# A change to a kernel

A Trainium2 kernel in Tile. Each change is traced through the code before it is run; then its result is given, and at the end why.

## The inputs

From the reference program:

~~~python
D_MODEL = 1024
BATCH = 1
SEQ = 512
DEPTH = 1
CHUNK = 64
Q_BLOCK = 128
MEM_LEN = 256
MIX_WIDTH = D_MODEL
FOX_WIDTH = MIX_WIDTH // 2
FOX_HEAD_DIM = 64
FOX_HEADS = FOX_WIDTH // FOX_HEAD_DIM
GLA_WIDTH = MIX_WIDTH - FOX_WIDTH
GLA_HEADS = 4
GLA_VALUE_DIM = GLA_WIDTH // GLA_HEADS
GLA_KEY_DIM = GLA_VALUE_DIM // 2
GLA_KEY_WIDTH = GLA_HEADS * GLA_KEY_DIM
GLA_GATE_RANK = 16
GLA_TAU = 16.0
XATTN_HEADS = 4
XATTN_HEAD_DIM = D_MODEL // XATTN_HEADS
D_FF = 4 * D_MODEL
EPS = 1e-6
IN_SIZES = (FOX_WIDTH, FOX_WIDTH, FOX_WIDTH, FOX_HEADS,
            GLA_KEY_WIDTH, GLA_KEY_WIDTH, GLA_WIDTH, GLA_GATE_RANK, GLA_WIDTH)
IN_WIDTH = sum(IN_SIZES)
DEPTH_2 = 2
N_A_LAYERS = DEPTH_2 // 2
N_B_LAYERS = DEPTH_2 - N_A_LAYERS
CONV_WIDTH = 31
HEAD_DIM = 64
N_HEADS = D_MODEL // HEAD_DIM
N_KV_HEADS = N_HEADS // 4
GROUP = N_HEADS // N_KV_HEADS
WINDOW = 128
BLOCK = 128
N_BUCKETS = 32
MAX_DISTANCE = 128
D_FF_2 = -(-8 * D_MODEL // (3 * 256)) * 256
NEG_INF = -1e30
def setup_inputs(seed=0):
    out = dict(first_inputs(seed))
    for name, value in second_inputs(seed + 1).items():
        if name != "x":
            out[name + "_2"] = value
    return out
def setup_inputs(seed=0):
    import zlib
    import numpy as np
    out = dict(_drawn_inputs(seed))
    spreads = {}
    factors = {'fox_b_f': 2.769,
     'fox_q_norm_g': 8.0,
     'fox_k_norm_g': 8.0,
     'gla_b_gate': 8.0,
     'gla_out_norm_g': 6.251,
     'norm_xattn_g': 8.0,
     'norm_mem_g': 8.0,
     'xattn_q_norm_g': 8.0,
     'xattn_k_norm_g': 8.0,
     'norm_mlp_g': 3.053,
     'conv_b_pw1_2': 49.09,
     'conv_b_dw_2': 27.128,
     'conv_ln_b_2': 53.76,
     'conv_b_pw2_2': 33.712,
     'norm_kv_2': 28.008,
     'sinks_2': 32.184,
     'norm_ffn_2': 8.0,
     'conv_ln_g_2': 8.0,
     'rel_bias_2': 3.026}
    for name, (base, spread) in spreads.items():
        noise = np.random.default_rng([zlib.crc32(name.encode()), seed]).standard_normal(out[name].shape)
        drawn = base * np.exp(spread * noise) if base else spread * noise
        out[name] = __import__('jax').numpy.asarray(drawn.astype(out[name].dtype))
    for name, factor in factors.items():
        out[name] = (out[name] * factor).astype(out[name].dtype)
    return out
~~~

## The kernel

This version passes the check below. Parts that the changes do not touch are left out, as marked.

~~~python
import math
from contextlib import ExitStack
import numpy as np
import concourse.bass as bass
import concourse.tile as tile
from concourse import bass_utils, mybir
from concourse._compat import with_exitstack
F32 = mybir.dt.float32
F32R = mybir.dt.float32r
BF16 = mybir.dt.bfloat16
I32 = mybir.dt.int32
U8 = mybir.dt.uint8
# ... lines 13 to 17 left out
P = 128
D = 1024
S = 512
NT = D // P
# ... lines 22 to 27 left out
TAPS = 31
PAD = TAPS - 1
FQ, FK, FV, FF, GQ, GK, GV, GLR, GR = 0, 512, 1024, 1536, 1544, 1800, 2056, 2568, 2584
COLS = {}
_n = 0
for _name, _w in [
    ("g_mix", 8), ("g_xat", 8), ("g_mem", 8), ("g_mlp", 8), ("g_mix0", 8), ("g_mix1", 8),
    ("g_ffn0", 8), ("g_ffn1", 8), ("g_kv", 8), ("g_fin", 8), ("b_pw1", 16), ("b_dw", 8),
    ("ln_g", 8), ("ln_b", 8), ("b_pw2", 8), ("b_gate", 2), ("g_gla", 4), ("g_fq", 1),
    ("g_fk", 1), ("g_xq", 2), ("g_xk", 2), ("b_f", 1), ("sinks", 16), ("w_dw", 8 * TAPS),
    ("rel", 16), ("w_g2", 256),
]:
    COLS[_name] = (_n, _w)
    _n += _w
NCOL = _n
PAIRS = [(t, 4 + t) for t in range(4)] + [(8 + t, 12 + t) for t in range(4)]
HPERM = [h for pair in PAIRS for h in pair]
FBLK = [8, 7, 7]
PHASED = [4, 5, 6, 7]
# ... lines 47 to 52 stand in the diff
    ratio = np.log(np.maximum(d, 1).astype(np.float32) / np.float32(max_exact)) / np.float32(
        math.log(128 / max_exact))
    large = max_exact + (ratio.astype(np.float32) * np.float32(16)).astype(np.int32)
    b = np.where(d < max_exact, d, np.minimum(large, 31))
    oh = np.zeros((P, 384), np.float32)
    for dd in range(128):
        oh[b[dd], 255 - dd] = 1.0
    neg = np.full((P, 384), NEG, np.float32)
    neg[:, 128:256] = 0.0
    return oh, neg
def shape_constants():
    ident = np.eye(P, dtype=np.float32)
    ones = np.ones((P, P), np.float32)
    q = np.arange(P)
    causal = np.where(q[None, :] <= q[:, None], 0.0, NEG).astype(np.float32)
    glam = ((q[:, None] // 64 == q[None, :] // 64) & (q[:, None] <= q[None, :])).astype(np.float32)
    reset = np.ones((P, S), np.float32)
    reset[:, ::64] = 0.0
# ... lines 71 to 77 left out
    return np.concatenate([ident, ones, causal, glam, reset, sel, oh, neg], axis=1)
KC = {"ident": (0, 128), "ones": (128, 128), "causal": (256, 128), "glam": (384, 128),
      "reset": (512, 512), "sel": (1024, 8), "oh": (1032, 384), "neg": (1416, 384)}
PHASES = ["mix", "xattn", "mlp", "conv", "ffn0", "band", "ffn1"]
def weight_plan(phases):
    r = lambda a, n: list(range(a, a + n))
    fm = lambda w, cols, r0=0, nk=8: ("fm", w, r0, nk, cols)
    tm = lambda w, c0: [("tm", w, 0, 4, r(c0, 512)), ("tm", w, 512, 4, r(c0, 512))]
    plan = []
    for ph in phases:
        if ph == "mix":
            first = r(FF, 8) + [-1] * 24 + r(GLR, 16) + [-1] * 80
            cols = first + r(GK, 256) + r(GQ, 256) + r(GR, 512) + [-1] * 128
            plan += [fm("w_in", cols[i * 256:(i + 1) * 256]) for i in range(5)]
# ... lines 92 to 96 left out
        elif ph == "xattn":
            plan += [fm("xattn_wq", r(i * 256, 256)) for i in range(4)]
            plan += [fm("xattn_wo", r(i * 256, 256)) for i in range(4)]
        elif ph == "mlp":
# ... lines 101 to 103 left out
        elif ph == "conv":
            plan += [fm("conv_w_pw1_2", r(i * 128, 128) + r(D + i * 128, 128)) for i in range(8)]
            plan += [fm("conv_w_pw2_2", r(i * 256, 256)) for i in range(4)]
        elif ph in ("ffn0", "ffn1"):
            l = int(ph[-1])
            f = 0
            for n in FBLK:
                for j in range(f, f + n):
                    plan.append(fm(("ffn_w_up_2", l), r(j * 128, 128) + r(DFF2 + j * 128, 128)))
                plan += [fm(("ffn_w_down_2", l), r(i * 256, 256), f * P, n) for i in range(4)]
                f += n
        elif ph == "band":
# ... lines 116 to 120 left out
def pack_weights(inp, plan):
# ... lines 122 to 132 left out
    for u, (kind, w, r0, nk, cols) in enumerate(plan):
        a = get(w)
        a = a[qr] if kind == "fmperm" else a[r0:r0 + nk * P]
        c = np.array(cols)
# ... lines 137 to 140 left out
def pack_cols(inp):
# ... lines 142 to 159 left out
    put("b_dw", fmv(A("conv_b_dw_2")))
# ... lines 161 to 177 left out
def matrix_order():
    out = [(t, g, m) for t in PHASED for g in range(4) for m in range(NMAT)]
    return out + [(t, k) for t in sorted(CUT) for k in range(CUT[t][0])]
def pack_matrices(inp):
# ... lines 182 to 184 left out
    for n, key in enumerate(order):
        a = out[n // 16, :, n % 16, :]
        if len(key) == 2:
            i = np.arange(P)
            a[i, i] = w[key[1], key[0] * P:(key[0] + 1) * P]
            continue
# ... lines 191 to 198 left out
def drive(main, filler):
    due = 0.0
    for want in main:
        due += want
        while due > 0:
            step = next(filler, None)
# ... lines 205 to 209 left out
def drain(filler):
    for _ in filler:
        pass
class Builder:
    def __init__(self, ctx, tc, phases, xT, memT, wst, cst, kst, mat, out):
# ... lines 215 to 223 left out
        self.tp = pool("tmp", 10)
# ... lines 225 to 229 left out
        self.raw, self.spl = {}, {}
        self.n = 0
    def nm(self, s):
        self.n += 1
        return f"{s}_{self.n}"
    def tmp(self, shape=None, dt=F32, name="t"):
        return self.tp.tile(shape or [P, S], dt, tag="t2k", name=self.nm(name))
    def small(self, shape, dt=F32, name="s"):
        return self.sp.tile(shape, dt, tag="small", name=self.nm(name), bufs=24)
    def bank(self, name="ps"):
        return self.pp.tile([P, S], F32, tag="ps", name=self.nm(name))
    def act_quad(self, name, halves=(0, 1)):
        a = {}
        for h in halves:
            for part in "HL":
                t = self.ap_.tile([P, 4, S], F32R, tag="a8", name=self.nm(name + part))
                a["q" + part, h] = t
                for k in range(4):
                    a[part, 4 * h + k] = t[:, k, :]
        return a
    @staticmethod
    def kt(a, part, k):
        return a[part, k]
    def col(self, name, i=0, n=1):
        o, w = COLS[name]
        return self.cst[:, o + i:o + i + n]
    def usize(self, u):
        kind, w, r0, nk, cols = self.plan[u]
        return nk, len(cols)
# ... lines 259 to 264 left out
        t = self.wp.tile([P, 2048], F32, tag="raw", name=self.nm("raw"))
        self.nc.sync.dma_start(out=t[:, :n], in_=self.wst[u, :, :n])
        self.raw[u] = t
        self.u_loaded += 1
    def open_unit(self):
        u = self.u_split
        nk, c = self.usize(u)
        H = self.wp.tile([P, 2048], F32R, tag="wH", name=self.nm("wH"))
        L = self.wp.tile([P, 2048], F32R, tag="wL", name=self.nm("wL"))
        view = lambda t: t[:, :nk * c].rearrange("p (k c) -> p k c", c=c)
        self.spl[u] = (view(H), view(L), nk)
        self.u_split += 1
        return H, L
    def split_cols(self, raw, H, L, s):
        self.nc.scalar.copy(H[:, s], raw[:, s])
        self.nc.vector.tensor_tensor(L[:, s], raw[:, s], H[:, s].bitcast(F32), ALU.subtract)
# ... lines 281 to 283 left out
    def split_high(self):
# ... lines 285 to 291 left out
        raw = self.raw.pop(u)
        H, L = self.open_unit()
        n = nk * c
        self.nc.scalar.copy(H[:, :n], raw[:, :n])
        self.low = lambda: self.nc.vector.tensor_tensor(L[:, :n], raw[:, :n], H[:, :n].bitcast(F32), ALU.subtract)
# ... lines 297 to 299 left out
    def unit(self, ahead=True):
        u = self.u_used
        while self.u_split <= u:
            self.split()
        self.u_used += 1
        while self.u_loaded <= u + 2 and self.u_loaded < len(self.plan):
            self.load()
        if ahead and self.u_split <= u + 1:
            self.split()
        return self.spl.pop(u)
# ... lines 310 to 314 left out
    def fm_steps(self, ps, W, ct, x, ks, first, last, n=S):
        H, L, nk = W
        cs = slice(ct * P, (ct + 1) * P)
        for k in ks:
            self.mm3(ps[:, :n], H[:, k, cs], L[:, k, cs], self.kt(x, "H", k)[:, :n],
                     self.kt(x, "L", k)[:, :n], k == first, k == last)
            yield 0.65
    def fm_gen(self, W, ct, x, done):
        nk = W[2]
        ps = self.bank("mm")
        yield from self.fm_steps(ps, W, ct, x, range(nk), 0, nk - 1)
        done(ps)
    def fm(self, W, ct, x):
        out = []
        drain(self.fm_gen(W, ct, x, out.append))
        return out[0]
    def tm_gen(self, x, nb, evac):
        banks = [self.bank("mm") for _ in range(nb)]
        for half in range(2):
            H, L, nk = self.unit()
# ... lines 335 to 343 left out
    def kouter(self, x, prepare):
        W = []
        ps = [self.bank("mm") for _ in range(4)]
        for k in range(4):
            prepare(k)
            if not W:
                W = [self.unit(), self.unit()] if self.u_used else self.first_units(2)
            for c in range(4):
                drain(self.fm_steps(ps[c], W[c // 2], c % 2, x, [k], 0, 7))
        for k in range(4, 8):
            prepare(k)
        return ps, lambda c: drain(self.fm_steps(ps[c], W[c // 2], c % 2, x, range(4, 8), 0, 7))
    def newton(self, v, n, out=None):
        nc = self.nc
        y = out if out is not None else self.small([P, n])
        i = self.small([P, n], I32)
        t = self.small([P, n])
        nc.vector.tensor_scalar(i, v.bitcast(I32), 1, None, ALU.arith_shift_right)
        nc.vector.tensor_scalar(y.bitcast(I32), i, -1, 0x5F3759DF, ALU.mult, ALU.add)
        for _ in range(3):
            nc.vector.tensor_tensor(t, y, y, ALU.mult)
            nc.vector.scalar_tensor_tensor(t, t, -0.5, v, ALU.mult, ALU.mult)
            nc.vector.scalar_tensor_tensor(y, t, 1.5, y, ALU.add, ALU.mult)
        return y
    def ssq_add(self, tiles_seen, src, n=S, eng=None):
        nc = self.nc
        if tiles_seen == 0:
            self.ssq = self.sp.tile([P, S], F32, tag="ssq", name=self.nm("ssq"), bufs=2)
            nc.scalar.activation(self.ssq[:, :n], src, AF.Square)
        else:
            q = self.tmp(name="sq")
            nc.scalar.activation(q[:, :n], src, AF.Square)
            (eng or nc.gpsimd).tensor_tensor(self.ssq[:, :n], self.ssq[:, :n], q[:, :n], ALU.add)
    def token_sums(self, src, n=S):
        nb = n // P
        ps = self.bank()
        for j in range(nb):
            self.nc.tensor.matmul(ps[:, j:j + 1], lhsT=src[:, j * P:(j + 1) * P], rhs=self.ones[:, 0:1],
                                  start=True, stop=True)
        return ps[:, :nb]
    def rms_col(self, n=S):
        nc = self.nc
        nb = n // P
        s = self.token_sums(self.ssq, n)
        v = self.small([P, nb])
        nc.vector.tensor_scalar(v, s, 1.0 / D, EPS, ALU.mult, ALU.add)
# ... lines 390 to 392 left out
    def diagonal(self, r, nb):
        dg = self.tmp([P, nb, P], name="dg")
# ... lines 395 to 397 left out
    def spread_ps(self, dg, nb):
        ps = self.bank()
        self.nc.tensor.matmul(ps[:, :nb * P], lhsT=self.ones, rhs=dg.rearrange("p a b -> p (a b)"), start=True,
# ... lines 401 to 409 left out
    def split_gain(self, x, k, src, gcol, n=S):
        H, L = self.kt(x, "H", k)[:, :n], self.kt(x, "L", k)[:, :n]
        self.nc.scalar.activation(H, src, AF.Copy, scale=gcol)
        self.nc.vector.scalar_tensor_tensor(L, src, gcol, H.bitcast(F32), ALU.mult, ALU.subtract)
    def split_ap(self, H, L, src):
        self.nc.scalar.copy(H, src)
        self.nc.vector.tensor_tensor(L, src, H.bitcast(F32), ALU.subtract)
    def split_plain(self, x, k, src):
        self.split_ap(x["H", k], x["L", k], src)
    def add_h(self, t, ps, bias=None):
        nc = self.nc
        if bias is None:
            nc.vector.tensor_tensor(self.h[:, t, :], ps, self.h[:, t, :], ALU.add)
        else:
            nc.vector.scalar_tensor_tensor(self.h[:, t, :], ps, bias, self.h[:, t, :], ALU.add, ALU.add)
    def finish_h(self, t):
        if t == 0 and self.gnext:
            self.x = self.act_quad("x")
        if self.gnext:
            self.split_gain(self.x, t, self.h[:, t, :], self.col(self.gnext, t))
            self.ssq_add(t, self.h[:, t, :])
        elif self.phases[-1] == "ffn1":
            self.ssq_add(t, self.h[:, t, :], eng=self.nc.vector)
            self.nc.scalar.activation(self.h[:, t, :], self.h[:, t, :], AF.Copy, scale=self.col("g_fin", t))
    def first_units(self, n):
        us = []
        for u in range(n):
            us.append(self.spl.pop(u))
            self.u_used += 1
        return us
    def build(self):
# ... lines 441 to 443 left out
        cols = COLS["w_g2"][0]
        self.cst = self.cp.tile([P, cols], F32, name="cst")
        self.kst = self.cp.tile([P, 256], F32, name="kst")
        self.h = self.hp.tile([P, NT, S], F32, name="h")
        self.ident = self.kst[:, 0:128]
        self.ones = self.kst[:, 128:256]
# ... lines 450 to 452 left out
        for u in range(2):
            raws.append(self.wp.tile([P, 2048], F32, tag="raw", name=self.nm("raw")))
        self.u_loaded = 2
        for k in range(0, NT, 2):
# ... lines 457 to 463 left out
        nc.scalar.dma_start(out=self.cst[:, o:], in_=self.cst_d[:, o:cols])
# ... lines 465 to 467 left out
        def prepare(k):
            if k in self.prepared:
                return
            self.prepared.add(k)
# ... lines 472 to 500 left out
    def project(self, y, bias=None, early=None):
        tiles = {}
# ... lines 503 to 512 left out
        def rest(done_ks):
# ... lines 514 to 526 left out
        self.nc.scalar.activation(o, ps, AF.Copy, scale=r)
# ... lines 528 to 553 left out
        nc.scalar.activation(a, a, AF.Exp, scale=-1.0)
# ... lines 555 to 558 left out
    def ph_mix(self, ph):
# ... lines 560 to 607 left out
        pre, rest = self.project(y)
# ... lines 609 to 613 left out
        for _ in range(12):
# ... lines 615 to 620 left out
    def fox(self, qk, fv, sel, chl, idb, cab, y):
# ... lines 622 to 624 left out
        def scores(i):
# ... lines 626 to 628 left out
            rs, cs = slice(j * 64, j * 64 + 64), slice(j * 64, j * 64 + 40)
# ... lines 630 to 666 left out
    def gla_front(self, pool, chl, E):
# ... lines 668 to 676 left out
        W = {}
# ... lines 678 to 708 left out
        for t in range(2):
# ... lines 710 to 713 left out
            bc.append(pool.tile([P, S], F32, name=f"bc{t}"))
# ... lines 715 to 719 left out
        for t in range(2):
# ... lines 721 to 731 left out
            dl = self.tmp([P, 8, 64], name="dl")
            nc.gpsimd.tensor_tensor(dl, bv[:, :, 63:64].to_broadcast([P, 8, 64]), bv, ALU.subtract)
            nc.scalar.activation(dl, dl, AF.Exp, scale=1.0 / 16)
            k2 = dl.rearrange("p c s -> p (c s)")
            nc.vector.tensor_tensor(k2, gk, k2, ALU.mult)
            nc.scalar.activation(dec[:, t, :], bv[:, :, 63], AF.Exp, scale=1.0 / 16)
            k2s.append(k2)
        sg = T([P, 4, S], "sg")
        for t in range(4):
# ... lines 741 to 745 left out
            zz = self.tmp(name="zz")
            nc.vector.tensor_tensor(zz, ps, rb, ALU.mult)
            nc.scalar.activation(sg[:, t, :], zz, AF.Silu)
        gv = self.ap_.tile([P, 4, S], F32, tag="a8", name="gv")
        drain(self.tm_gen(x, 4, lambda b, ps: nc.scalar.activation(gv[:, b, :], ps, AF.Copy, scale=r[:, b:b + 1])))
        E.update(r=r, kd=kd, qd=qd, k2t=k2t, dec=dec, sg=sg, gv=gv)
    def gla_back(self, pool, gm, E):
# ... lines 753 to 758 left out
        def scores(bp, j):
# ... lines 760 to 762 left out
            ps = self.bank().rearrange("p (a t c) -> p a t c", a=2, t=2)
# ... lines 764 to 769 left out
        def state(c):
            b, rs = c // 2, slice((c % 2) * 64, (c % 2) * 64 + 64)
            ps = self.bank()
# ... lines 773 to 775 left out
            for t in range(2):
                for j in range(2):
# ... lines 778 to 781 left out
                    else:
                        nc.vector.scalar_tensor_tensor(sprev[hs, t, c + 1, :], sprev[hs, t, c, :],
                                                       dec[hs, t, c:c + 1], src, ALU.mult, ALU.add)
# ... lines 785 to 789 left out
        on = []
        for bp in range(2):
            oo = [self.tmp([P, 2, 2, P], name="oo") for _ in range(2)]
            for j in range(2):
                rs = slice(j * 64, j * 64 + 64)
                ps = self.bank().rearrange("p (a t c) -> p a t c", a=2, t=2)
# ... lines 796 to 813 left out
        for h in range(4):
            ps = self.bank()
            for b in range(4):
                nc.tensor.transpose(ps[:, b * P:(b + 1) * P], on[b][:, h * P:(h + 1) * P], self.ident)
            t = self.tmp(name="yt")
            nc.vector.scalar_tensor_tensor(t, ps, self.col("g_gla", h), sg[:, h, :], ALU.mult, ALU.mult)
            self.split_plain(y, 4 + h, t)
            yield 1.0
    def softmax(self, ps, n):
        nc = self.nc
        m, s = self.small([P, 1]), self.small([P, 1])
        nc.vector.reduce_max(m, ps, axis=AX.X, negate=True)
        p = self.tmp(name="p")
# ... lines 827 to 830 left out
    def memory_kv(self):
        nc = self.nc
        keep = self.ssq
        raw = []
        for i in range(4):
            t = self.tmp([P, 2, M], name="mem")
            nc.scalar.dma_start(out=t, in_=self.memT[:, 2 * i:2 * i + 2, :])
            raw.append(t)
        mx = {}
        for part in "HL":
            t = self.ap_.tile([P, 8, M], F32R, tag="a8", name=self.nm("mx"))
            for k in range(8):
                mx[part, k] = t[:, k, :]
        for k in range(8):
            src = raw[k // 2][:, k % 2, :]
            self.split_gain(mx, k, src, self.col("g_mem", k), M)
            self.ssq_add(k, src, M)
        gqk = self.px.tile([P, 2], F32, name="gqk")
        nc.vector.tensor_tensor(gqk, self.col("g_xq", 0, 2), self.col("g_xk", 0, 2), ALU.mult)
# ... lines 850 to 853 left out
        def put(rows):
            def ev(b, ps):
                if rm[0] is None:
                    rm[0] = self.rms_col(M)
                rows.append(self.tm_rows(ps, rm[0][:, b:b + 1]))
            return ev
        rows = [[], []]
        def turn(g):
            for b in range(2):
                ps = self.transposes(rows[g][b])
                for j in range(2):
                    nc.scalar.activation(kx[:, 4 * g + j:4 * g + 4:2, b * P:(b + 1) * P], ps[:, j::2, :], AF.Copy,
                                         scale=gqk[:, j:j + 1])
        for g in range(2):
            yield from self.tm_gen(mx, 2, put(rows[g]))
            self.head_norm(rows[g], 2, 256)
        for g in range(2):
            yield from self.tm_gen(mx, 2, lambda b, ps: nc.scalar.activation(
                vx[:, b, g * S:(g + 1) * S], ps, AF.Copy, scale=rm[0][:, b:b + 1]))
            turn(g)
        self.ssq = keep
    def ph_xat(self, ph):
# ... lines 876 to 880 left out
        with tc.tile_pool(name="p3", bufs=2) as pool:
# ... lines 882 to 884 left out
            def queries(hd):
                W = self.unit()
# ... lines 887 to 889 left out
                for i in range(2):
                    def done(ps):
                        nc.scalar.copy(q[:, i, :], ps)
                        s = self.tmp(name="xsq")
                        nc.scalar.activation(s, ps, AF.Square)
                        sq.append(s)
                    yield from self.fm_gen(W, i, x, done)
# ... lines 897 to 900 left out
                nc.vector.tensor_tensor(sq[0], sq[0], sq[1], ALU.add)
                st[hd] = sq[0]
            def factors(hd):
                sm = self.token_sums(st[hd])
                v = self.small([P, 4])
                nc.vector.tensor_tensor(v, sm, r2, ALU.mult)
                nc.vector.tensor_scalar(v, v, 1.0 / 256, EPS, ALU.mult, ALU.add)
# ... lines 908 to 912 left out
            def scores(hd, bp):
                q, rq = qs[hd], rqs[hd]
                ps = self.bank("xs").rearrange("p (a b) -> p a b", b=M)
# ... lines 916 to 920 left out
                m, s = self.small([P, 2]), self.small([P, 2])
                nc.vector.reduce_max(m, ps, axis=AX.X, negate=True)
                nc.vector.tensor_tensor(m, m, rq[:, 2 * bp:2 * bp + 2], ALU.mult)
                p = self.tmp([P, 2, M], name="xp")
                for j in range(2):
                    b = 2 * bp + j
                    nc.scalar.activation(p[:, j, :], ps[:, j, :], AF.Exp, bias=m[:, j:j + 1],
                                         scale=rq[:, b:b + 1], accum_out=s[:, j:j + 1])
# ... lines 929 to 931 left out
            def turn(hd, bp):
                p = probs.pop((hd, bp))
                ps = self.bank("xt").rearrange("p (k a b) -> p k a b", k=2, a=2)
# ... lines 935 to 937 left out
                pt = self.tmp([P, 2, 2, P], name="xpt")
                (nc.vector.tensor_copy if bp else nc.scalar.copy)(pt, ps)
                pts[hd, bp] = pt.rearrange("p k a b -> p k (a b)")
            def values(hd, bp):
                pt = pts.pop((hd, bp))
                if bp == 0:
                    pos[hd] = [self.bank("xo") for _ in range(2)]
# ... lines 945 to 965 left out
            pre, rest = self.project(y)
# ... lines 967 to 969 left out
            rest(range(6))
    def ph_mlp(self, ph):
# ... lines 972 to 974 left out
        for fb in range(4):
            hid = self.act_quad("hid")
            for u in range(4):
                W = self.unit()
                for i in range(2):
                    ps = self.fm(W, i, x)
                    if rb is None:
                        rb = self.rms_late()
                    t = self.tmp(name="u")
                    nc.vector.scalar_tensor_tensor(t, ps, 0.0, rb, ALU.max, ALU.mult)
                    nc.scalar.activation(t, t, AF.Square)
# ... lines 986 to 989 left out
    def down(self, hid, last):
        for u in range(4):
            W = self.unit()
            for i in range(2):
                t = 2 * u + i
                self.add_h(t, self.fm(W, i, hid))
                if last:
                    self.finish_h(t)
    def ph_ffn(self, ph):
# ... lines 999 to 1001 left out
        for bi, n in enumerate(FBLK):
            hid = self.act_quad("hid")
            for j in range(n):
                W = self.unit()
                pg = self.fm(W, 0, x)
                if rb is None:
                    rb = self.rms_late()
                g = self.tmp(name="g")
                nc.vector.tensor_tensor(g, pg, rb, ALU.mult)
                nc.scalar.activation(g, g, AF.Silu)
                nc.gpsimd.tensor_tensor(g, g, rb, ALU.mult)
                pu = self.fm(W, 1, x)
# ... lines 1014 to 1016 left out
    def ph_con(self, ph):
        nc, tc = self.nc, self.tc
        x = self.x
        with tc.tile_pool(name="pc", bufs=1) as pool:
            ys = [pool.tile([P, S], F32, name=f"cy{t}x") for t in range(NT)]
            wd = lambda t, k: self.col("w_dw", t * TAPS + k)
            glus, side, other, pcs, xs, es, mats = {}, {}, {}, {}, {}, {}, []
            place = {key: n for n, key in enumerate(matrix_order())}
            direct = [t for t in range(NT) if t not in PHASED]
            W_ = 4 * (P + NMAT - 1)
            def load_matrices(n):
                for _ in range(n):
                    if len(mats) < self.mat.shape[0]:
                        m = self.ap_.tile([P, 16, P], F32, tag="a8", name=self.nm("mat"))
                        nc.sync.dma_start(out=m, in_=self.mat[len(mats)])
                        mats.append(m)
# ... lines 1033 to 1045 left out
            def phased(t):
                ps = pcs[t] = self.bank("pc")
                for g in range(4):
                    for m in range(NMAT):
                        nc.tensor.matmul(ps[:, g * P:(g + 1) * P], lhsT=matrix(t, g, m), rhs=xs[t][:, g, m:m + P],
                                         start=m == 0, stop=m == NMAT - 1)
            def from_phases(t):
                e = self.tmp(name="ce")
                nc.scalar.copy(e, pcs.pop(t))
                d = self.dp.tile([P, S], F32, name=f"qh{t}x")
                nc.sync.dma_start(out=d, in_=e)
                eb = es[t] = self.tmp([P, 4, P], name="cf")
                for g in range(4):
                    nc.sync.dma_start(out=eb[32 * g:32 * g + 32],
                                      in_=bass.AP(d.tensor, d.offset + g * P, [[S, 32], [32 * S, 4], [1, P]]))
            def reorder(t):
                nc.scalar.activation(ys[t].rearrange("p (q r) -> p q r", r=4),
                                     es.pop(t).rearrange("p r q -> p q r"), AF.Identity, bias=self.col("b_dw", t))
            def tap(t, k):
                return glus[t][:, 2 + k:2 + k + S]
            def diagonals(t):
                pc = pcs[t] = self.bank("pc")
# ... lines 1068 to 1070 left out
            def products(t):
                acc = []
                ks = range(CUT[t][1], TAPS)
                for n, k in enumerate(ks):
                    pr = pool.tile([P, S], F32, tag="cyb" if n < 2 else "cpr", name=self.nm("cpr"),
                                   bufs=4 if n < 2 else 3)
                    nc.scalar.activation(pr, tap(t, k), AF.Copy, scale=wd(t, k))
                    if n < 2:
                        acc.append(pr)
                    else:
                        nc.gpsimd.tensor_tensor(acc[n % 2], acc[n % 2], pr, ALU.add)
                    if k == ks[-1]:
                        nc.gpsimd.tensor_tensor(acc[0], acc[0], acc[1], ALU.add)
                        side[t] = acc[0]
                    yield
            def chains(t):
                y = ys[t]
                y3 = other[t] = pool.tile([P, S], F32, tag="cyc", name=self.nm("cyc"), bufs=2)
                dst, have = [y, y3], [False, False]
                for n, k in enumerate(range(*CUT[t])):
                    c = n % 2
                    if have[c]:
                        nc.vector.scalar_tensor_tensor(dst[c], tap(t, k), wd(t, k), dst[c], ALU.mult, ALU.add)
                    elif c:
                        nc.vector.tensor_scalar(y3, tap(t, k), wd(t, k), None, ALU.mult)
                    else:
                        nc.vector.tensor_scalar(y, tap(t, k), wd(t, k), self.col("b_dw", t), ALU.mult, ALU.add)
                    have[c] = True
                    yield
            def merge(t):
                y = ys[t]
                nc.vector.tensor_tensor(y, y, other.pop(t), ALU.add)
                if t in pcs:
                    nc.vector.tensor_tensor(y, y, pcs.pop(t), ALU.add)
                nc.vector.tensor_tensor(y, y, side.pop(t), ALU.add)
# ... lines 1106 to 1108 left out
            def fill(steps):
                for which, n in zip(queues, steps):
                    while n > 0 and which["at"] < min(len(ready), merged[0] + 2):
                        if "gen" not in which:
                            which["gen"] = which["make"](ready[which["at"]])
                        if next(which["gen"], which) is which:
# ... lines 1115 to 1121 left out
            def means(t):
                nc.tensor.matmul(mean, lhsT=self.ones, rhs=ys[t], start=not summed, stop=len(summed) == NT - 1)
                summed.append(t)
# ... lines 1125 to 1133 left out
            def phased_last(t):
                for g in range(4):
                    if g % 2 == 0:
                        ps = self.bank("pc")
                    pg = ps[:, g % 2 * P:g % 2 * P + P]
                    for m in range(NMAT):
                        nc.tensor.matmul(pg, lhsT=matrix(t, g, m), rhs=xs[t][:, g, m:m + P],
                                         start=m == 0, stop=m == NMAT - 1)
                    yield
                    gs = slice(32 * g, 32 * g + 32)
                    for r in range(4):
                        rs = slice(32 * r, 32 * r + 32)
                        nc.vector.scalar_tensor_tensor(ys[t][gs, r::4], pg[rs], self.col("b_dw", t)[gs],
                                                       m0[rs, r::4], ALU.add, ALU.subtract)
            def open_gates(u, W):
                ahead = self.u_split <= self.u_used
                if ahead:
                    self.split_high()
                pa, pg = gates.pop(u)
                a, g = self.tmp(name="ca"), self.tmp(name="cg")
# ... lines 1154 to 1159 stand in the diff
                    nc.vector.scalar_tensor_tensor(glu, a, self.col("b_pw1", u), g, ALU.add, ALU.mult)
                    gather(u)
                elif u in PHASED:
                    glu = glus[u] = padded("glu")
                    view = lambda v: v.rearrange("p (q r) -> p r q", r=4)
                    o = glu.rearrange("p (r q) -> p r q", r=4)
                    nc.gpsimd.memset(o[:, :, :NMAT - 1], 0.0)
                    nc.vector.scalar_tensor_tensor(o[:, :, NMAT - 1:], view(a), self.col("b_pw1", u), view(g),
                                                   ALU.add, ALU.mult)
                    to_phases(u)
                else:
                    glu = glus[u] = padded("glu")
                    nc.gpsimd.memset(glu[:, :W_ - S], 0.0)
                    nc.vector.scalar_tensor_tensor(glu[:, W_ - S:], a, self.col("b_pw1", u), g, ALU.add, ALU.mult)
                    ready.append(u)
                fill(FILL["gate"])
                if ahead:
                    self.split_low()
                fill(FILL["rest"])
            def spread(col):
                dg = self.tmp([P, 4, P], name="dg")
                for j in range(4):
                    if j % 2:
                        nc.scalar.activation(dg[:, j, :], self.ident, AF.Copy, scale=col[:, j:j + 1])
                    else:
                        nc.vector.tensor_scalar(dg[:, j, :], self.ident, col[:, j:j + 1], None, ALU.mult)
                return self.spread_ps(dg, 4)
            yy = self.act_quad("yc")
            def front(t):
                y = ys[t]
                nc.vector.tensor_tensor(y, y, R, ALU.mult)
                nc.vector.tensor_tensor(y, y, dR, ALU.subtract)
                nc.scalar.activation(y, y, AF.Silu, bias=self.col("ln_b", t), scale=self.col("ln_g", t))
                nc.scalar.copy(yy["H", t], y)
# ... lines 1194 to 1202 stand in the diff
                            continue
                        if s in ok and s not in done["phased"]:
                            phased(s)
                            done["phased"].append(s)
                        elif s in done["phased"] and s not in done["from"]:
# ... lines 1208 to 1216 stand in the diff
                    if t == 0:
                        rb = self.rms_late()
                    gates[t] = pa, self.fm(W, 1, x)
                    if t == 0:
                        if self.u_split <= self.u_used:
                            self.split()
                        continue
                    if t < 3:
# ... lines 1225 to 1284 stand in the diff
                nc.vector.tensor_tensor(q, s1[:, :4], s1[:, :4], ALU.mult)
                nc.vector.scalar_tensor_tensor(v, s1[:, 4:], EPS, q, ALU.add, ALU.subtract)
                r = self.newton(v, 4)
                R = spread(r)
                nc.vector.tensor_tensor(dr, s1[:, :4], r, ALU.mult)
                dR = spread(dr)
                ps4 = [self.bank("mm") for _ in range(4)]
                for t in range(NT + 1):
                    if t < NT:
                        front(t)
                    if t > 0:
                        back(t - 1)
                        if t <= 4:
                            for c in range(4):
                                drain(self.fm_steps(ps4[c], W[c // 2], c % 2, yy, [t - 1], 0, 7))
            for t in range(NT):
                if t < 4:
                    drain(self.fm_steps(ps4[t], W[t // 2], t % 2, yy, range(4, 8), 0, 7))
                    ps = ps4[t]
                else:
                    if t % 2 == 0:
                        W2 = self.unit()
                    ps = self.fm(W2, t % 2, yy)
                self.add_h(t, ps, self.col("b_pw2", t))
                self.finish_h(t)
    def rel_table(self):
        nc = self.nc
        oh, ng = self.tmp([P, 384], name="oh"), self.tmp([P, 384], name="ng")
        nc.scalar.dma_start(out=oh, in_=self.kst_d[:, KC["oh"][0]:KC["oh"][0] + 384])
        nc.scalar.dma_start(out=ng, in_=self.kst_d[:, KC["neg"][0]:KC["neg"][0] + 384])
        ps = self.bank()
        o = COLS["rel"][0]
        nc.tensor.matmul(ps[:16, :384], lhsT=self.cst[:32, o:o + 16], rhs=oh[:32, :], start=True, stop=True)
        t = self.tmp([P, 384], name="rt")
        nc.vector.tensor_tensor(t[:16, :], ps[:16, :384], ng[:16, :], ALU.add)
# ... lines 1320 to 1322 left out
    def ph_ban(self, ph):
        nc, tc = self.nc, self.tc
        xkv = self.x
        with tc.tile_pool(name="p8", bufs=1) as pool:
# ... lines 1327 to 1330 left out
            W = self.unit()
            ps = [self.fm(W, i, xkv) for i in range(2)]
            for k in range(NT):
                self.split_gain(xq, k, self.h[:, k, :], self.col("g_mix1", k))
            r = self.rms_col()
            nc.scalar.dma_start(out=bias, in_=self.rel_table())
            H, L, _ = self.unit()
            for b in range(4):
                pv = self.bank("mm")
# ... lines 1340 to 1346 left out
                nc.scalar.activation(vv[:, b, :], pv[:, :M], AF.Copy, scale=r[:, b:b + 1])
# ... lines 1348 to 1350 left out
            def queries(u):
                W = self.unit()
                q = pool.tile([P, 2, S], F32, tag="q", name=self.nm("q"), bufs=2)
                qs[u] = q
                for i in range(2):
                    yield from self.fm_gen(W, i, xq, lambda ps: nc.scalar.copy(q[:, i, :], ps))
            drain(queries(0))
            y = {}
            pre, rest = self.project(y)
# ... lines 1360 to 1367 left out
            def main():
                for i in range(n + 3):
# ... lines 1370 to 1383 left out
                    while want > 0:
                        s = next(fill[cur[0]], None)
# ... lines 1386 to 1392 left out
            rest(range(4))
    def band_scores(self, st, item, qs, kk, bias, r8):
# ... lines 1395 to 1403 left out
        ps = self.bank("bs").rearrange("p (a b) -> p a b", b=M)
# ... lines 1405 to 1407 left out
        s = self.tmp([P, 2, M], name="bs")
        nc.vector.scalar_tensor_tensor(s[:, :, k0:], ps[:, :, k0:], r8[:, b:b + 1], bias[:, hs, k0:],
                                       ALU.mult, ALU.add)
        m, e, d = self.small([P, 2]), self.small([P, 2]), self.small([P, 2])
# ... lines 1412 to 1415 left out
        nc.vector.tensor_tensor(e, sink, m, ALU.subtract)
# ... lines 1417 to 1420 left out
        nc.vector.tensor_tensor(d, d, e, ALU.add)
# ... lines 1422 to 1424 left out
    def band_turn(self, st, item):
        nc = self.nc
        u, b, j = item
        s = st["probs"].pop(item)
        kbs = [1] if b == 0 else [0, 1]
        ps = self.bank("bt").rearrange("p (k a b) -> p k a b", k=2, a=2)
# ... lines 1431 to 1433 left out
        pt = self.tmp([P, 2, 2, P], name="bpt")
        (nc.vector.tensor_copy if j else nc.scalar.copy)(pt[:, kbs[0]:], ps[:, kbs[0]:])
        st["pts"][item] = pt.rearrange("p k a b -> p k (a b)")
    def band_values(self, st, item, vv, y):
        nc = self.nc
        u, b, j = item
        pt = st["pts"].pop(item)
# ... lines 1441 to 1443 left out
        if j == 0:
            st["po"][u, b] = self.bank("bo")
# ... lines 1446 to 1460 left out
def pack(inputs, phases):
    f = np.float32
    fmx = lambda a, n: np.ascontiguousarray(np.asarray(a)[0].T.reshape(NT, P, n).transpose(1, 0, 2))
# ... lines 1464 to 1471 left out
def program(arrays, phases):
    import concourse.bacc as bacc
    nc = bacc.Bacc("TRN2", target_bir_lowering=False, num_devices=1)
    args = [nc.dram_tensor(n, a.shape, mybir.dt.from_np(a.dtype), kind="ExternalInput").ap()
            for n, a in arrays.items()]
    args.append(nc.dram_tensor("out_0_dram", (P, NT, S), F32, kind="ExternalOutput").ap())
# ... lines 1478 to 1486 left out
~~~

## The check

Each version is built for the chip and then run in the instruction-level simulator with its race detector on. The run must end, and the outputs must be finite and agree with the reference within bounds. A version can fail by a data race, a semaphore race, a deadlock, NaN or inf, wrong values, a read of memory that it has not written, or a refusal by the build. The simulator fills memory that was never written with NaN and refuses most reads of bytes that still belong to an earlier tile. Tile gives a tile its slot at its first write; tiles of one tag take their slots in the order in which the code first writes them, while other ready work may be reordered; a deadlock over slots is found when the kernel is built. The race detector takes semaphore waits and drains, with what follows from them, as order. Queue order serves between TensorE's matmuls and transposes, except in the row-tile case below; on another engine it does not order a compute instruction's write after an earlier compute instruction's read, whatever the distance. It also counts as data races, when nothing orders them, two engines on one PSUM bank and 32-partition quadrant, reads included; two matmuls from different row tiles of one tiling mode into one bank and quadrant; and two Pool instructions in which different Q7 cores both read or both write the same 16 partitions, the cores being counted from each operand's start partition. A wait on an engine's compute instruction covers its earlier compute instructions. Most reads of SBUF or PSUM bytes last written under another tensor's name are refused, padding included.

## Change 1, to the kernel above

~~~diff
--- before.py
+++ after.py
@@ -47,6 +47,7 @@
 CUT = {0: (0, 18), 1: (0, 18), 2: (0, 18), 3: (0, 18)}
 FILL = {"sigmoid": (2, 2), "gate": (2, 2), "rest": (5, 4), "tail": (5, 4)}
 NMAT = 9
+BASE = [0, 1, 2, 4]
 def t5_bucket_onehot():
     max_exact = 16
     d = np.arange(128)
@@ -1154,6 +1155,8 @@
                 nc.vector.tensor_tensor(g, pg, rb, ALU.mult)
                 nc.vector.tensor_tensor(a, pa, rb, ALU.mult)
                 nc.scalar.activation(g, g, AF.Sigmoid, bias=self.col("b_pw1", 8 + u))
+                if u == NT - 1:
+                    nc.scalar.activation(self.small([P, 1]), self.ones[:, 0:1], AF.Silu)
                 fill(FILL["sigmoid"] if u < NT - 1 else (1, 0))
                 if u == NT - 1:
                     glu = glus[u] = self.tmp(name="glu")
@@ -1194,9 +1197,8 @@
             def back(t):
                 nc.vector.tensor_tensor(yy["L", t], ys[t], yy["H", t].bitcast(F32), ALU.subtract)
             last = NT - 1
-            early = [t for t in range(NT) if t < last - 1]
             with tc.manual_schedule():
-                done = {"phased": [], "from": [], "reorder": []}
+                done = {"phased": [], "from": [], "base": []}
                 def phase_steps(ok):
                     for s in PHASED:
                         if s == last:
@@ -1208,9 +1210,9 @@
                             from_phases(s)
                             done["from"].append(s)
                             load_matrices(3)
-                        elif s in done["from"] and s not in done["reorder"]:
+                        elif s in done["from"] and s in BASE and s not in done["base"]:
                             reorder(s)
-                            done["reorder"].append(s)
+                            done["base"].append(s)
                 for t in range(NT):
                     W = self.unit(ahead=False)
                     pa = self.fm(W, 0, x)
@@ -1225,60 +1227,73 @@
                         load_matrices(2)
                     open_gates(t - 1, W)
                     phase_steps(range(t - 1))
-                phase_steps([last - 2])
+                for s in PHASED:
+                    if s < last - 1 and s not in done["phased"]:
+                        phased(s)
+                        done["phased"].append(s)
                 open_gates(last, W)
+                W = [self.unit(ahead=False), self.unit(ahead=False)]
                 load_matrices(9)
+                for t in BASE:
+                    if t in PHASED and t not in done["base"]:
+                        if t not in done["from"]:
+                            from_phases(t)
+                            done["from"].append(t)
+                        reorder(t)
+                mean, sums = self.bank("cm"), self.bank("cs")
+                sum0, m0, sdev, ssq = (self.tmp(name="cy") for _ in range(4))
+                add = lambda o, a, b: nc.gpsimd.tensor_tensor(o, a, b, ALU.add)
+                add(sum0, ys[BASE[0]], ys[BASE[1]])
+                for t in BASE[2:]:
+                    add(sum0, sum0, ys[t])
+                nc.tensor.matmul(mean, lhsT=self.ones, rhs=sum0, start=True, stop=True)
+                nc.scalar.activation(m0, mean, AF.Copy, scale=1.0 / (P * len(BASE)))
                 phased(last - 1)
-                W = [self.unit(ahead=False), self.unit(ahead=False)]
-                sum0 = self.tmp(name="cy")
-                n0 = 0
-                def presum(t):
-                    nonlocal n0
-                    if n0 == 1:
-                        nc.gpsimd.tensor_tensor(sum0, ys[first], ys[t], ALU.add)
-                    elif n0 > 1:
-                        nc.gpsimd.tensor_tensor(sum0, sum0, ys[t], ALU.add)
-                    n0 += 1
-                first = direct[0]
+                seen = []
+                def square(t):
+                    q = self.tmp(name="cq")
+                    nc.scalar.activation(q, ys[t], AF.Square)
+                    return q
+                def stats(t):
+                    q = square(t)
+                    seen.append(q)
+                    if len(seen) > 1:
+                        add(ssq, seen[0] if len(seen) == 2 else ssq, q)
                 for s in PHASED:
                     if s < last and s not in done["from"]:
                         from_phases(s)
                         done["from"].append(s)
+                for t in BASE:
+                    nc.gpsimd.tensor_tensor(ys[t], ys[t], m0, ALU.subtract)
                 while merged[0] < len(direct):
                     fill(FILL["rest"])
-                for t in direct:
-                    presum(t)
-                for t in early:
-                    if t in PHASED:
-                        if t not in done["reorder"]:
-                            reorder(t)
-                        presum(t)
+                rest = [t for t in direct if t not in BASE]
+                for t in rest:
+                    nc.vector.tensor_tensor(ys[t], ys[t], m0, ALU.subtract)
+                for t in BASE + rest:
+                    stats(t)
                 outs = phased_last(last)
                 next(outs)
-                mean = self.bank("cm")
-                nc.tensor.matmul(mean, lhsT=self.ones, rhs=sum0, start=True, stop=True)
-                m0 = self.tmp(name="cm")
-                nc.scalar.activation(m0, mean, AF.Copy, scale=1.0 / (P * len(early)))
-                sums = self.bank("cs")
-                cols = [(j, w) for j in range(4) for w in range(2)]
-                def stats(t):
-                    q = self.tmp(name="cq")
-                    nc.scalar.activation(q, ys[t], AF.Square)
-                    for j, w in cols:
-                        nc.tensor.matmul(sums[:, 4 * w + j:4 * w + j + 1], lhsT=(ys[t], q)[w][:, j * P:(j + 1) * P],
-                                         rhs=self.ones[:, 0:1], start=t == 0 and j + w == 0,
-                                         stop=t == last and j + w == 4)
-                for t in range(last):
-                    if t == last - 1:
-                        reorder(t)
-                    nc.vector.tensor_tensor(ys[t], ys[t], m0, ALU.subtract)
-                    if t % 2 == 1:
-                        next(outs, None)
-                    if t >= 2:
-                        stats(t - 2)
+                next(outs)
+                n = 0
+                for t in PHASED[:-1]:
+                    if t in BASE:
+                        continue
+                    view = lambda v: v.rearrange("p (q r) -> p q r", r=4)
+                    nc.vector.scalar_tensor_tensor(view(ys[t]), es.pop(t).rearrange("p r q -> p q r"),
+                                                   self.col("b_dw", t), view(m0), ALU.add, ALU.subtract)
+                    next(outs, None)
+                    stats(t)
+                    rest.append(t)
+                add(sdev, ys[rest[0]], ys[rest[1]])
+                for t in rest[2:]:
+                    add(sdev, sdev, ys[t])
                 drain(outs)
-                for t in range(last - 2, NT):
-                    stats(t)
+                q = square(last)
+                for i, (part, w) in enumerate(((sdev, 0), (ssq, 1), (ys[last], 0), (q, 1))):
+                    for j in range(4):
+                        nc.tensor.matmul(sums[:, 4 * w + j:4 * w + j + 1], lhsT=part[:, j * P:(j + 1) * P],
+                                         rhs=self.ones[:, 0:1], start=i + j == 0, stop=i == 3 and j == 3)
                 v, q, dr = self.small([P, 4]), self.small([P, 4]), self.small([P, 4])
                 s1 = self.small([P, 8])
                 nc.vector.tensor_scalar(s1, sums[:, :8], 1.0 / D, None, ALU.mult)
~~~

### Trace

1. Hunks in order.
   - `BASE = [0, 1, 2, 4]` is a new module constant.
   - `open_gates` gains, for u = 7, a Silu of `self.ones[:, 0:1]` into a fresh `small` tile.
   - `early` goes, and `done["reorder"]` becomes `done["base"]`. `phase_steps` now reorders only blocks in `BASE`, so only 4.
   - After the gate loop, a loop of `phased` replaces `phase_steps([last - 2])`.
   - The two `unit` calls move ahead of `load_matrices(9)`.
   - `mean`, `sums`, `sum0`, `m0`, `sdev` and `ssq` are set up early, and `m0` comes from four blocks.
   - Subtractions split between Pool and Vector. Squares are summed on Pool. Blocks 5 and 6 are reordered and shifted by one Vector instruction. `sums` is filled by 16 matmuls instead of 64.

2. Silu warm-up. The input is `self.ones`, a slice of `kst` already used by `token_sums`. The output is a `[P, 1]` tile of tag `small` (24 slots), written once and never read. Its slot is released after its only accessor. Nothing numeric depends on it.

3. The phased pipeline by hand. `phase_steps(range(t - 1))` at t = 6 covers blocks up to 4, so `phased(4)` runs. At t = 7 it covers up to 5: block 4 takes `from_phases(4)` with `load_matrices(3)`, then `phased(5)` runs.
   - The new loop over `s < last - 1` finds 4 and 5 both in `done["phased"]` and adds nothing.
   - After `open_gates(last, W)`, block 4 is in `from` and not in `base`, so `reorder(4)` pops `es[4]` and writes all of `ys[4]`, bias included.
   - `phased(6)` reads matrices 72 to 107, groups 4 to 6 of nine (4 x 4 x 9 = 144, by 16). `load_matrices(9)` precedes it. No index is missing.

4. Are `ys[0]`, `ys[1]`, `ys[2]` final when `add(sum0, ys[BASE[0]], ys[BASE[1]])` is issued? This matters twice: the new sums leave out the deviations of `BASE`, which vanish only if `m0` is their true mean, and a later first chain write would erase a subtraction.
   - One chain has 18 steps, one product run 13; allow one more each for exhaustion, 19 and 14. Three blocks need at most 57 and 42.
   - A gate offers 2+2+5 = 9 to the first queue and 2+2+4 = 8 to the second. Gate 0 has nothing ready at its sigmoid fill, giving 7 and 6.
   - After gate 6 the totals are 7 + 6 x 9 = 61 and 6 + 6 x 8 = 54. Gate 7 adds `(1, 0)`, `(2, 2)`, `(5, 4)`: 69 and 60.
   - Whichever queue holds the chains, 57 is covered by 60 and 42 is far behind. The limit `merged[0] + 2` does not stall this: block 0 finishes around gate 2, well before block 2 is due.
   - The lines that call `merge` and advance `merged[0]` are left out; on the printed counts blocks 0 to 2 are merged before the add. Block 3 may not be (four chains need at least 72), and it is not in `BASE`.

5. `m0`. `sum0` adds four tiles on Pool; the ones matmul sums 128 partitions; the scale is 1/(128 x 4) = 1/512. The result is the token mean over the base blocks, repeated on every partition. Pool reads only SBUF here; Scalar reads `mean` from PSUM. All Pool operands start at partition 0, so each core stays on its own 16 partitions.

6. Subtractions. `for t in BASE` subtracts in place on Pool. `while merged[0] < len(direct)` then finishes block 3, whose `merge(3)` touches only `ys[3]`. `rest` is `[3]`, and Vector subtracts there. Each block is shifted once: 5 and 6 by the fused instruction, 7 inside `phased_last`. Could `phased_last` read `m0` early? Its first read is after the first `next`, and `m0` was written far above.

7. The fused instruction for 5 and 6: output `view(ys[t])` is `[128, 128, 4]`, input 0 is `es` as `p q r`, `[128, 128, 4]`, and input 1 is `view(m0)`, the same shape. The scalar is a `[128, 1]` column. It computes (e + b_dw) - m0, all in SBUF from partition 0, which fits VectorE's two streams. The permutation equals the one in `reorder`. `es[5]` and `es[6]` are written by the catch-up `from_phases` loop before this.

8. `outs`. Two `next` calls give matmuls g = 0, evacuation g = 0 and matmuls g = 1. Block 5's `next` evacuates g = 1 and issues g = 2; block 6's evacuates g = 2 and issues g = 3; `drain` finishes. All four groups of `ys[7]` are written before `square(last)`. Groups 0 and 1 share a bank, but they share one tile too, so bank dependencies order Vector's reads against the later matmuls. Group 0 is complete when group 1's start clears the bits.

9. `sums`. The start flag is set only at i = j = 0. The Trainium skill's PSUM page says such a matmul clears the written bits of the bank over the quadrants it writes, here all four, while a matmul without it overwrites where the bit is clear and adds where set. Columns 1 to 3 and 4 to 7 are therefore overwritten on first touch; i = 2 adds to columns 0 to 3, i = 3 to columns 4 to 7. No second start intervenes.

10. Algebra. The base deviations sum to zero per token over 512 features. `sdev` = block 3 + 5 + 6, and i = 2 adds block 7. `ssq`: the second call writes `ssq` from `seen[0]` and q, later calls add; seven blocks enter, and i = 3 adds the eighth. The variance is unchanged by a common shift, and `front` multiplies the shifted `ys` and subtracts mean deviation times r. Rounding left in the base sum is tiny against the spread of values.

11. Slots. Tag `t2k` has 10. At the squares the held tiles are `m0`, `es[5]`, `es[6]`, `q` of blocks 0 and 1, and `ssq`: six. `sdev` comes after the `es` tiles end. PSUM: `pcs[5]` now lives until after `phased(6)`, beside `mean` and `pcs[6]`; `sums` gets its bank only at its first matmul. Afterwards two spread banks and four `ps4` make six.

12. The earlier units. Each `unit(ahead=False)` splits into `wH`/`wL` after the last gate matmuls, and its raw loads need only raw slots whose split is already issued. Matrix loads queued behind them on sync wait on earlier work alone. The slot counts of these pools are left out, but no tile's life is extended across a needed write.

13. Names. `q` is rebound after its last matmul, and `rest`, `seen`, `view` and `add` are bound before use. `early`, `first` and `cols` have no remaining printed reader.

14. Weighing. No fault was met. The riskiest access is the early read of `ys[0]` to `ys[2]` into `sum0`; the fill counts through `fill(FILL["rest"])` of gate 7 close it, with the merge lines unseen. The forecast is a pass, with wrong values the likeliest alternative.

Verdict before the run: it passes the check (chance of passing: 83 in 100).

### Result

The version passed the check.

## Why change 1 passed

A near version deadlocked:

~~~text
DeadlockException: Deadlock detected!
Tile wH_1019_6535 (needed by I-6537, InstTensorCopy from kernel.py::296) is waiting for a slot of tag 'wH' of pool 'w' (bufs=2); all of that tag's slots are held by wH_1016_6529, wH_996_6425.
Tile raw_1072_6954 (needed by I-6955, InstDMACopy from kernel.py::267) is waiting for a slot of tag 'raw' of pool 'w' (bufs=2); all of that tag's slots are held by raw_1015_6527, raw_1018_6533.
If the tiles on a line above must be live at the same time, raise bufs= for their tag or give some of them another tag.
  line 1492, in kernel: nc = program(arrays, PHASES)
  line 1487, in program: with tile.TileContext(nc) as tc:
~~~

From that version to this one:

~~~diff
--- before.py
+++ after.py
@@ -1232,7 +1232,13 @@
                         phased(s)
                         done["phased"].append(s)
+                open_gates(last, W)
                 W = [self.unit(ahead=False), self.unit(ahead=False)]
-                open_gates(last, W)
                 load_matrices(9)
+                for t in BASE:
+                    if t in PHASED and t not in done["base"]:
+                        if t not in done["from"]:
+                            from_phases(t)
+                            done["from"].append(t)
+                        reorder(t)
                 mean, sums = self.bank("cm"), self.bank("cs")
                 sum0, m0, sdev, ssq = (self.tmp(name="cy") for _ in range(4))
~~~

The easiest place to break is the order of `open_gates(last, W)` and the two `unit(ahead=False)` calls. `open_gates` starts with `ahead = self.u_split <= self.u_used` and, if true, `split_high()`, which opens a new `wH`/`wL` pair. During `open_gates(6, W)` that split already made the first of the two output-projection units. So at `open_gates(last, W)` `u_split` is one above `u_used`, `ahead` is false, and no third unit is opened. The two units then take the two `wH` slots that the message gives (`bufs=2`).

The near version took the units first. Both counters were then equal, so `split_high()` opened a third unit, `wH_1019`. Its `InstTensorCopy` waits while `wH_996` and `wH_1016` hold both slots; by the naming order these are the two units in `W`. Their last readers are the `ps4` matmuls, issued after all the statistics and after `front(t)`, whose Scalar work follows that copy (the cycle is likely; the message names slots, not the pair). The raw line is a consequence: `raw_1015` and `raw_1018` stay held, so `raw_1072` cannot load.

The deciding rule, from the message and code: a tag's slot frees only after the last use of its tile, so no third tile may be written while both are needed.

On a chip. No chip run of this version is shown, and a pass in the simulator leaves that open.

The trace in hindsight. The forecast was right. One clause of step 12 is false: not each `unit(ahead=False)` splits, since `open_gates(6, W)` had already split the first of the two units and only the second call splits; the other steps hold. Recounted: 61 and 54 fill steps after gate 6, 69 and 60 after gate 7, matrices 72 to 107 for `phased(6)`, and 16 matmuls into `sums`.

The forecast rested mainly on step 4's early sum and step 9's bank flags, and both hold. The slot risk that the near version met fell in step 12, which checked the unit loads but not `ahead` in `open_gates`; it left the slot counts open. The message gives two slots for `wH` and two for `raw`, and the pass settles that they suffice here. Step 4 rested on the left-out merge lines; the pass is consistent with its count.

To carry over. When a change moves a call that takes prefetched weight units past a routine that may prefetch another, recompute the split and used counters at that routine's test and count live tiles of the tag against its slots.
